# A change to a kernel

A Trainium2 kernel in raw Bass. Each change is traced through the code before it is run; then its result is given, and at the end why.

## The inputs

From the reference program:

~~~python
D_MODEL = 1024
BATCH = 1
SEQ = 128
DEPTH = 1
DEC_BATCH = 1
DEC_SEQ = 1024
PAST_LEN = 128
GRID_W = 64
HEAD_DIM = 64
ATTN_WIDTH = D_MODEL // 2
N_HEADS = ATTN_WIDTH // HEAD_DIM
N_KV_HEADS = max(N_HEADS // 4, 1)
Q_PER_KV = N_HEADS // N_KV_HEADS
KV_WIDTH = N_KV_HEADS * HEAD_DIM
CONV_WIDTH = D_MODEL - ATTN_WIDTH
CONV_K = 3
WINDOW = 128
BLOCK = 128
ROPE_BASE = 10000.0
AXIS_DIM = HEAD_DIM // 2
N_FREQ = AXIS_DIM // 2
N_GROUPS = 4
EXPERTS_PER_GROUP = 8
N_EXPERTS = N_GROUPS * EXPERTS_PER_GROUP
TOP_K = 2
D_EXPERT = D_MODEL // 4
IN_WIDTH = ATTN_WIDTH + 2 * KV_WIDTH + 3 * CONV_WIDTH
EPS = 1e-6
NEG = -1e30
SCALE = HEAD_DIM ** -0.5
kernel_name = "hybrid_swa_shortconv_hmoe_diffusion_step"
_drawn_inputs = setup_inputs
def setup_inputs(seed: int = 0) -> dict:
    key = jax.random.key(seed)
    ks = jax.random.split(key, 32)
    f32 = jnp.float32
    def nrm(k, shape, scale):
        return jax.random.normal(k, shape, f32) * scale
    L, D = DEPTH, D_MODEL
    return {
        "x_prompt": nrm(ks[0], (BATCH, SEQ, D), 1.0),
        "x_sample": nrm(ks[1], (DEC_BATCH, DEC_SEQ, D), 1.0),
        "cache_k": nrm(ks[2], (DEC_BATCH, DEPTH, PAST_LEN, N_KV_HEADS, HEAD_DIM), 1.0),
        "cache_v": nrm(ks[3], (DEC_BATCH, DEPTH, PAST_LEN, N_KV_HEADS, HEAD_DIM), 1.0),
        "c": nrm(ks[4], (DEC_BATCH, D), 1.0),
        "c_ctx": nrm(ks[5], (D,), 1.0),
        "w_mod": nrm(ks[6], (L, D, 6 * D), 0.5 * D ** -0.5),
        "b_mod": nrm(ks[7], (L, 6 * D), 0.02),
        "norm1_g": 1.0 + nrm(ks[8], (L, D), 0.02),
        "w_in": nrm(ks[9], (L, D, IN_WIDTH), D ** -0.5),
        "conv_w": nrm(ks[10], (L, CONV_K, CONV_WIDTH), CONV_K ** -0.5),
        "conv_b": nrm(ks[11], (L, CONV_WIDTH), 0.02),
        "sink": nrm(ks[12], (L, N_HEADS), 0.5),
        "attn_out_g": 1.0 + nrm(ks[13], (L, ATTN_WIDTH), 0.02),
        "conv_out_g": 1.0 + nrm(ks[14], (L, CONV_WIDTH), 0.02),
        "w_o": nrm(ks[15], (L, ATTN_WIDTH + CONV_WIDTH, D), (ATTN_WIDTH + CONV_WIDTH) ** -0.5),
        "norm2_g": 1.0 + nrm(ks[16], (L, D), 0.02),
        "w_coarse": nrm(ks[17], (L, D, N_GROUPS), D ** -0.5),
        "b_coarse": nrm(ks[18], (L, N_GROUPS), 0.01),
        "w_fine": nrm(ks[19], (L, D, N_EXPERTS), D ** -0.5),
        "b_fine": nrm(ks[20], (L, N_EXPERTS), 0.01),
        "w_gate": nrm(ks[21], (L, N_EXPERTS, D, D_EXPERT), D ** -0.5),
        "w_up": nrm(ks[22], (L, N_EXPERTS, D, D_EXPERT), D ** -0.5),
        "w_down": nrm(ks[23], (L, N_EXPERTS, D_EXPERT, D), D_EXPERT ** -0.5),
        "final_g": 1.0 + nrm(ks[24], (D,), 0.02),
    }
def setup_inputs(seed=0):
    import zlib
    import numpy as np
    out = dict(_drawn_inputs(seed))
    spreads = {}
    factors = {'norm1_g': 3.063,
     'conv_b': 8.0,
     'sink': 64.0,
     'attn_out_g': 8.0,
     'conv_out_g': 5.815,
     'norm2_g': 3.738,
     'b_coarse': 6.193,
     'b_fine': 8.0,
     'final_g': 8.106,
     'cache_k': 8.0,
     'cache_v': 8.0}
    for name, (base, spread) in spreads.items():
        noise = np.random.default_rng([zlib.crc32(name.encode()), seed]).standard_normal(out[name].shape)
        drawn = base * np.exp(spread * noise) if base else spread * noise
        out[name] = __import__('jax').numpy.asarray(drawn.astype(out[name].dtype))
    for name, factor in factors.items():
        out[name] = (out[name] * factor).astype(out[name].dtype)
    return out
~~~

## The kernel

This version passes the check below. Parts that the changes do not touch are left out, as marked.

~~~python
import concourse.bass as bass
from concourse import mybir
from contextlib import ExitStack
import numpy as np
P = 128
D = 1024
KD = D // P
N_LAT, N_CTX = 1024, 128
T = N_LAT + N_CTX
NT = T // P
NB = N_LAT // P
HD = 64
# ... lines 13 to 16 left out
GROUPS, PER_GROUP = 4, 8
NE = GROUPS * PER_GROUP
TOPK = 2
FE = 256
NROUTE = GROUPS + NE
# ... lines 22 to 26 left out
NEG = -1e30
# ... lines 28 to 34 left out
def build(nc, a):
    F32, F32R = mybir.dt.float32, mybir.dt.float32r
    I32, U32 = mybir.dt.int32, mybir.dt.uint32
    ACT, ALU = mybir.ActivationFunctionType, mybir.AluOpType
    AX = mybir.AxisListType.X
# ... lines 40 to 47 left out
    class Chain:
        def __init__(self, eng, name):
            self.eng, self.sem, self.count = eng, sem(name), 0
        def link(self, ins):
            ins.then_inc(self.sem, 1)
            self.count = self.count + 1
            self.eng.wait_ge(self.sem, self.count)
    def spread(ap, n):
        return ap.unsqueeze(2).to_broadcast([ap.shape[0], ap.shape[1], n])
    def at(ap, start, n):
        return ap[:, start:start + n] if isinstance(start, int) else ap[:, ds(start, n)]
    def raw(ap):
        return ap.bitcast(F32)
    h2_rows = nc.dram_tensor("h2_rows", (T, D), F32, kind="Internal").ap()
# ... lines 62 to 64 left out
    mod_g2 = nc.dram_tensor("mod_g2", (1, 2 * D), F32, kind="Internal").ap()
    with root:
        sb = allocator(root)
        PS = root.enter_context(nc.psum_tensor("PS", [P, 8, 512], F32))
        ident = sb("ident", [P, P])
# ... lines 70 to 72 left out
        logits = sb("logits", [P, NT, NROUTE])
        before = sb("before", [P, P])
        row_id = sb("row_id", [P, TOPK, NT])
        slot_id = sb("slot_id", [P, P])
        er = sb("er", [P, 2, NE])
        ones = sb("ones", [P, P])
        eps_col = sb("eps_col", [P, 1])
        chain = Chain(None, "s_chain")
# ... lines 81 to 85 left out
        cat = sb24("cat", [P, KD, T])
        HALF, FC = KD // 2 * 2 * FE, FE // P
# ... lines 88 to 90 left out
        with ExitStack() as same:
            gu_lo, w_d = expert_weights(same)
# ... lines 93 to 98 left out
        with ExitStack() as same:
            w_gu = allocator(same)("w_gu", [P, 3, 2, HALF])
# ... lines 101 to 163 left out
        s_proj = sem("s_proj")
# ... lines 165 to 170 left out
        s_tap = sem("s_tap")
# ... lines 172 to 192 left out
        s_wolo = sem("s_wolo")
# ... lines 194 to 202 left out
        with ExitStack() as st:
# ... lines 204 to 408 left out
            def att_scalar(act):
# ... lines 410 to 423 left out
                def high(n):
                    act.wait_ge(s_wi[n % 2], 16 * (n // 2 + 1))
                    act.wait_ge(s_proj, n - 1)
                    act.activation(w_hi[n % 2][:], w_raw[n % 2][:], ACT.Copy).then_inc(s_whi, 1)
# ... lines 428 to 517 left out
                def weigh(m, v):
                    b, slot, q = m // QG, 2 * (m % QG) + v, 2 * m + v
                    wide = chunks_of(b) * P
                    act.wait_ge(s_masked, q + 1)
                    if q == 0:
                        act.wait_ge(s_proj, IN_CHUNKS)
                    if q >= 4:
                        act.wait_ge(s_pT, q - 3)
                    act.activation(probs[q % 4][:, 0:wide + 1], scores[:, slot, 0:wide + 1],
                                   ACT.Exp, bias=neg_max[:, slot:slot + 1], scale=-1.0,
                                   accum_out=total[:, b % 2, slot:slot + 1]).then_inc(s_exp, 1)
# ... lines 529 to 555 left out
            def att_vector(dve):
# ... lines 557 to 715 left out
                turn = chain
# ... lines 717 to 803 left out
                for s in range(0, NSTEP + 6, 2):
# ... lines 805 to 823 left out
                    if s == NSTEP - 4:
                        dve.wait_ge(s_chi, 1)
                        dve.tensor_tensor(cat_lo[0][:], tile(cat, 0), raw(cat_hi[0][:]),
                                          ALU.subtract).then_inc(s_clo, 1)
                    if s % QG == 0 and s >= 2 * QG:
                        out(s // QG - 2)
            def att_tensor(pe):
                def turn(t):
                    pe.wait_ge(s_xn, t + 1)
                    if EARLY > t >= 2:
                        pe.wait_ge(s_keptd if t % 2 else s_kept, t // 2)
                    if t > EARLY:
                        pe.wait_ge(s_kept if t % 2 else s_keptd, 5 if t % 2 else 3)
                    cols = xn[t % 2][:].rearrange("p (q k) -> p k q", k=KD)
                    for k in range(KD):
                        last = pe.transpose(
                            PS[:, turn_banks(t)[k // 4], (k % 4) * P:(k % 4 + 1) * P],
                            cols[:, k, :], ident[:])
                    last.then_inc(s_xT, 1)
# ... lines 843 to 934 left out
                def turn_keys():
# ... lines 936 to 939 left out
                    pe.transpose(PS[:, 6, P:2 * P], ck_raw, ident[:]).then_inc(s_turned, 1)
# ... lines 941 to 985 left out
                def turn(m, v):
                    q = 2 * m + v
                    if m == 0:
                        pe.wait_ge(s_raw, 6)
                    pe.wait_ge(s_norm, q + 1)
                    if m:
                        pe.wait_ge(s_pTs[v], m)
                    for c in range(chunks_of(m // QG)):
                        last = pe.transpose(PS[:, 4 + v, c * P:(c + 1) * P],
                                            probs[q % 4][:, 1 + c * P:1 + (c + 1) * P],
                                            ident[:])
                    last.then_inc(s_pT, 1)
# ... lines 998 to 1051 left out
        s_rows = [sem(f"s_rows{c}") for c in range(2)]
# ... lines 1053 to 1060 left out
        s_main = sem("s_main")
        s_att = sem("s_att")
        s_comb = sem("s_comb")
        s_gm = sem("s_gm")
        s_x2 = sem("s_x2")
        s_xsq = sem("s_xsq")
        s_xstd = sem("s_xstd")
        s_xr = sem("s_xr")
        s_h2a = sem("s_h2a")
        s_cols, cols_base = s_table, 48
        s_prep, prep_base = s_turned, 4
        s_xg, xg_base = s_sinkcol, 2
        s_h2 = sem("s_h2")
        s_h2out = [sem(f"s_h2out{i}") for i in range(2)]
        s_h2last = sem("s_h2last")
# ... lines 1076 to 1081 stand in the diff
        s_both = sem("s_both")
        s_prefix = sem("s_prefix")
        s_within = sem("s_within")
# ... lines 1085 to 1087 left out
        s_count = sem("s_count")
# ... lines 1089 to 1093 left out
        s_gatesum = sem("s_gatesum")
        s_gx = [sem(f"s_gx{i}") for i in range(3)]
        s_zero = sem("s_zero")
        s_hi = sem("s_hi")
        s_lo = sem("s_lo")
# ... lines 1099 to 1103 left out
        entry = sb45("entry", [P, TOPK, NT, 2, NE])
# ... lines 1105 to 1110 left out
        count = sb45("count", [P, 1], I32)
        with ExitStack() as st:
            sb4 = allocator(st, "right")
# ... lines 1114 to 1116 left out
            with ExitStack() as same:
                allocator(same, "right")("below_gu_hi", [P, 6 * D])
                gu_hi0 = allocator(same, "right")("gu_hi0", [P, 2, HALF], F32R)
            rows = sb4("rows", [P, 2, 3, D])
# ... lines 1121 to 1123 left out
            xt = [sb4(f"xt{i}", [P, D]) for i in range(2)]
            h2_0 = sb4("h2_0", [P, D])
            csq = sb4("csq", [P, KD, P])
            h2 = [h2_0, sb4("h2_1", [P, D])]
            h2T = sb4("h2T", [P, KD, P])
            w_rt = sb4("w_rt", [P, KD, P // 2])
            b_rt = sb4("b_rt", [P, NROUTE])
            att = sb4("att", [P, D])
            mix = sb4("mix", [P, D])
            gstd = sb4("gstd", [P, 2])
            grs = sb4("grs", [P, 2])
# ... lines 1135 to 1140 stand in the diff
            ci = sb4("ci", [P, 3, GROUPS])
            fm = sb4("fm", [P, 3, NE])
            eq = sb4("eq", [P, TOPK, 3, NE])
            oh = sb4("oh", [P, TOPK, NT, NE])
            both = sb4("both", [P, NT, NE])
            run = sb4("run", [P, NT + 1, NE])
            near = sb4("near", [P, TOPK, 5, P])
            tot = sb4("tot", [P, NE])
            no_slot = sb4("no_slot", [P, NE])
            countf = sb4("countf", [P, 1])
            w_gain = sb4("w_gain", [P, KD, P // 2])
            gain_col = sb4("gain_col", [P, KD])
# ... lines 1153 to 1159 stand in the diff
            GROUP_TILES = [(0, 2), (2, 2), (4, 2), (6, 3)]
            PLACE_AT = [0, 2, 0, 2]
            ATT_BANKS, CONV_BANKS = PS[:, 0:2, :], PS[:, 2:4, :]
            HALF_COLS = [slice(0, 512), slice(512, 1024)]
            HALF_CHUNKS = [slice(0, KD // 2), slice(KD // 2, KD)]
            halves = (lambda ap: ap.rearrange("p (a n) -> p a n", a=2))
            def tile(ap, t):
                return ap[:, :, t * P:(t + 1) * P]
            def chunks(ap):
                return ap.rearrange("p (k n) -> p k n", n=P)
            def mix_sync(sp):
                def load_gu(n, h):
                    sp.dma_start(w_gu[:, n % 3, h, :], a["w_gu"][n, h]
                                 ).then_inc(s_wgu[n % 3][h], 16)
                def load_d(n):
                    sp.dma_start(w_d[:, n % 3, :], a["w_down"][n]).then_inc(s_wd[n % 3], 16)
                def load(t):
                    if t >= 2:
                        sp.wait_ge(s_x2, t - 1)
                    sp.dma_start(xt[t % 2][:], a["x_all"][:, t, :]).then_inc(s_xt[t % 2], 16)
                def store(t):
                    sp.wait_ge(s_h2, t + 1)
                    sp.dma_start(h2_rows[t * P:(t + 1) * P, :], h2[t % 2][:]
                                 ).then_inc(s_h2out[t % 2], 16)
                def spread_rows(c):
                    sp.dma_start(rows[:, c, :, :].rearrange("p v n -> p (v n)"),
                                 mod_rows[c:c + 1, 0:3 * D].to_broadcast([P, 3 * D])
                                 ).then_inc(s_rows[c], 16)
# ... lines 1188 to 1194 left out
                sp.dma_start(row_id[:], a["row_id"]).then_inc(s_p5, 16)
                sp.dma_start(slot_id[:], a["slot_id"]).then_inc(s_p5, 16)
                sp.wait_ge(s_pv, NB)
                sp.dma_start(b_rt[:], a["b_route"].to_broadcast([P, NROUTE])).then_inc(s_p4, 16)
# ... lines 1199 to 1208 left out
                load_d(2)
                for t in range(LAST):
# ... lines 1211 to 1224 stand in the diff
                    four = csq[:].rearrange("p (g c) n -> p g c n", g=2)
                    pool.tensor_tensor(four[:, :, 0:2, :], four[:, :, 0:2, :],
# ... lines 1227 to 1235 left out
                pool.tensor_tensor(shift_T, ones[:].unsqueeze(1).to_broadcast([P, KD, P]),
                                   spread(shift_col[:], P), ALU.mult).then_inc(s_prep, 1)
                for t in range(1, NT):
                    fold_squares(t)
# ... lines 1240 to 1253 stand in the diff
                pool.wait_ge(s_h2out[1], 16 * 4)
                pool.wait_ge(s_tab, 2)
                for n in range(3):
                    pool.indirect_dma_start(
                        out=xrows[:, n, :], out_offset=None, in_=h2_rows,
                        in_offset=bass.IndirectOffsetOnAxis(tabg[:, n:n + 1].bitcast(U32), 0),
                        bounds_check=T - 1, oob_is_err=False).then_inc(s_gx[n], 16)
            def mix_scalar(act):
                def prepare(t):
                    act.wait_ge(s_o, t + 1)
                    act.activation(csq[:], tile(cat, t), ACT.Square).then_inc(s_csq, 1)
                    if t > 1:
                        prepare_high(t)
                def prepare_high(t):
                    act.activation(cat_hi[t % 2][:], tile(cat, t), ACT.Copy).then_inc(s_chi, 1)
# ... lines 1269 to 1274 left out
                def exps_coarse(b):
                    t0, n = GROUP_TILES[b]
                    act.wait_ge(s_rdve, 2 * b + 1)
                    act.activation(ce[:, t0:t0 + n, :], ce[:, t0:t0 + n, :], ACT.Exp
                                   ).then_inc(s_rexp, 1)
                def exps_fine(b):
                    t0, n = GROUP_TILES[b]
                    act.wait_ge(s_rdve, 2 * b + 2)
# ... lines 1283 to 1293 left out
                def body(t):
# ... lines 1295 to 1297 left out
                    act.wait_ge(s_main, t + 1)
                    act.wait_ge(s_grs, t + 1)
                    if t:
                        act.wait_ge(s_comb, t)
                    act.activation(halves(att[:]), ATT_BANKS, ACT.Copy,
                                   scale=grs[:, 0:1]).then_inc(s_att, 1)
                    act.wait_ge(s_x2, t + 1)
                    if t:
                        act.wait_ge(s_xr, t)
                    act.activation(chunks(att[:]), tile(cat, t), ACT.Square,
                                   accum_out=xss[:, 0:1]).then_inc(s_xsq, 1)
# ... lines 1309 to 1315 left out
                def last_att(i):
                    act.wait_ge(s_main, NT + i)
                    act.wait_ge(s_grs, NT)
                    act.wait_ge(s_comb, LAST)
                    act.activation(att[:, HALF_COLS[i]], PS[:, i, :], ACT.Copy,
                                   scale=grs[:, 0:1]).then_inc(s_att, 1)
                def last_square(i):
                    act.wait_ge(s_x2, NT + i)
                    act.wait_ge(s_xr, LAST)
# ... lines 1325 to 1327 left out
                def last_turned():
                    act.wait_ge(s_h2T, NT)
                    act.wait_ge(s_route, LAST)
                    act.activation(h2T[:, HALF_CHUNKS[0], :].rearrange("p k n -> p (k n)"),
                                   PS[:, 4, :], ACT.Copy).then_inc(s_h2Tc, 1)
                def high(h):
                    act.wait_ge(s_wgu[0][h], 16)
                    act.activation(gu_hi0[:, h, :], w_gu[:, 0, h, :], ACT.Copy).then_inc(s_hi, 1)
# ... lines 1336 to 1341 left out
                turned(LAST - 1)
                last_square(0)
                last_att(1)
                last_turned()
                last_square(1)
# ... lines 1347 to 1354 stand in the diff
                chain.eng = dve
                link = chain.link
                def low(t):
                    dve.wait_ge(s_chi, t + 1)
                    if t >= 2:
                        dve.wait_ge(s_main, t - 1)
                    dve.tensor_tensor(cat_lo[t % 2][:], tile(cat, t), raw(cat_hi[t % 2][:]),
                                      ALU.subtract).then_inc(s_clo, 1)
                def group_rs(t):
                    dve.wait_ge(s_gstd, t + 1)
                    if t:
                        dve.wait_ge(s_comb, t)
                    dve.reciprocal(grs[:], gstd[:]).then_inc(s_grs, 1)
                def combine(t, c, n, conv, cols, ks):
                    dve.wait_ge(s_att, n + 1)
                    if n:
                        dve.wait_ge(s_x2, n)
                    dve.scalar_tensor_tensor(conv[0], conv[1], grs[:, 1:2], conv[2],
                                             ALU.mult, ALU.add).then_inc(s_comb, 1)
                    dve.wait_ge(s_comb, n + 1)
                    dve.wait_ge(s_rows[c], 16)
# ... lines 1376 to 1379 left out
                    dve.tensor_tensor(tile(cat, t)[:, ks, :], chunks(mix[:, cols]),
                                      chunks(xt[t % 2][:, cols]), ALU.add).then_inc(s_x2, 1)
                def modulate(t, c, n, cols, ks):
                    dve.wait_ge(s_xr, t + 1)
# ... lines 1384 to 1387 left out
                    dve.tensor_tensor(h2[t % 2][:, cols], h2[t % 2][:, cols], rows[:, c, 1, cols],
                                      ALU.add).then_inc(s_h2, 1)
                def reciprocal_root(t):
                    dve.wait_ge(s_xstd, t + 1)
                    dve.reciprocal(xss[:, 2:3], xss[:, 1:2]).then_inc(s_xr, 1)
# ... lines 1393 to 1407 left out
                def logit(t, bank):
# ... lines 1409 to 1412 left out
                    dve.tensor_tensor(logits[:, t:t + 1, :], PS[:, bank:bank + 1, 0:NROUTE],
                                      b_rt[:].unsqueeze(1), ALU.add).then_inc(s_logit, 1)
                def rep(row, n):
                    return row.unsqueeze(1).to_broadcast([P, n, row.shape[1]])
                def lowest(out, values, best, numbers, t0, n, scratch):
                    if n == 1:
                        link(dve.scalar_tensor_tensor(scratch, values, best[:, t0:t0 + 1],
                                                      rep(numbers, 1), ALU.is_equal, ALU.mult))
                    else:
                        link(dve.tensor_tensor(scratch, values, spread(best[:, t0:t0 + n],
                                                                       numbers.shape[1]),
# ... lines 1424 to 1430 stand in the diff
                    coarse, fine = logits[:, tiles, 0:GROUPS], logits[:, tiles, GROUPS:]
                    f, q = fm[:, 0:n, :], eq[:, 0, 0:n, :]
                    link(dve.tensor_reduce(cmax[:, tiles], coarse, AX, ALU.max))
                    dve.tensor_tensor(ce[:, tiles, :], coarse, spread(cmax[:, tiles], GROUPS),
                                      ALU.subtract).then_inc(s_rdve, 1)
                    lowest(grp, coarse, cmax, erm[:, 0, 0:GROUPS], t0, n, ci[:, 0:n, :])
# ... lines 1437 to 1444 stand in the diff
                        link(dve.tensor_tensor(oh[:, k, tiles, :], rep(erm[:, 0, :], n),
                                               spread(e01[:, tiles], NE), ALU.is_equal))
                        if k == 0:
                            link(dve.scalar_tensor_tensor(f, oh[:, 0, tiles, :], 2 * NEG, f,
                                                          ALU.mult, ALU.add))
                    dve.tensor_tensor(both[:, tiles, :], oh[:, 0, tiles, :], oh[:, 1, tiles, :],
                                      ALU.add).then_inc(s_both, 1)
                    dve.tensor_tensor(v1[:, tiles], v1[:, tiles], v0[:, tiles], ALU.subtract
                                      ).then_inc(s_rdve, 1)
                    link(dve.tensor_tensor(
                        entry[:, :, tiles, 0, :], oh[:, :, tiles, :],
                        row_id[:, :, tiles].unsqueeze(3).to_broadcast([P, TOPK, n, NE]), ALU.mult))
                def counted(t0, n, totals):
                    for i in range(n):
                        link(dve.tensor_tensor(run[:, t0 + i + 1, :], run[:, t0 + i, :],
                                               totals[:, i * NE:(i + 1) * NE], ALU.add))
                def own_slot(t0, n, within):
                    q = eq[:, :, 0:n, :]
# ... lines 1463 to 1478 stand in the diff
                    link(dve.tensor_reduce(csum[:, tiles], ce[:, tiles, :], AX, ALU.add))
                    link(dve.scalar_tensor_tensor(csum[:, tiles], ex[:, tiles], 1.0, csum[:, tiles],
                                                  ALU.add, ALU.mult))
                    link(dve.reciprocal(gates[:, 0, tiles], csum[:, tiles]))
                    link(dve.tensor_tensor(gates[:, 1, tiles], gates[:, 0, tiles], ex[:, tiles],
                                           ALU.mult))
                    link(dve.tensor_tensor(
                        entry[:, :, tiles, 1, :], oh[:, :, tiles, :],
                        gates[:, :, tiles].unsqueeze(3).to_broadcast([P, TOPK, n, NE]), ALU.mult))
                    dve.sem_inc(s_gate, 1)
                def place(b):
                    t0, n = GROUP_TILES[b]
                    at0 = PLACE_AT[b]
                    dve.tensor_tensor(
                        near[:, :, at0:at0 + n, :],
                        slot_id[:].unsqueeze(1).unsqueeze(1).to_broadcast([P, TOPK, n, P]),
                        slotf[:, :, t0:t0 + n].unsqueeze(3).to_broadcast([P, TOPK, n, P]),
                        ALU.is_equal).then_inc(s_match, 1)
# ... lines 1497 to 1505 left out
                def meanwhile(t):
                    if t == 2:
                        dve.wait_ge(s_p5, 64)
                        link(dve.tensor_scalar(erm[:], er[:], 64.0, None, ALU.subtract))
                        link(dve.memset(run[:, 0, :], 0.0))
                    if t in (2, 4, 6):
                        if t >= 4:
                            add_table((t - 4) // 2)
                        choose(t // 2 - 1)
                    if t in (3, 5):
# ... lines 1516 to 1525 stand in the diff
                def last_combine(i):
                    combine(LAST, 1, LAST + i,
# ... lines 1528 to 1535 stand in the diff
                last_combine(1)
                dve.wait_ge(s_h2T, NT + 1)
                dve.wait_ge(s_route, LAST)
# ... lines 1539 to 1560 stand in the diff
                dve.tensor_scalar(no_slot[:], tot[:], 0.0, float(BIG), ALU.is_equal, ALU.mult
                                  ).then_inc(s_empty, 1)
                dve.wait_ge(s_empty, 1)
                dve.scalar_tensor_tensor(tab[:], tot[:], -1.0, no_slot[:], ALU.add, ALU.add
                                         ).then_inc(s_tab, 1)
                dve.wait_ge(s_tab, 1)
# ... lines 1567 to 1584 stand in the diff
                    pe.wait_ge(s_clo, t + 1)
                    if t:
                        pe.wait_ge(s_att, t)
                if n == 0 and g == 1 and t:
                    pe.wait_ge(s_comb, t)
                if t == 0:
                    pe.wait_ge(s_masked, 2 * NT * QG - 2 + 2 * g)
                o = PS[:, 2 * g + n, :]
                for k in range(4 * g, 4 * g + 4):
                    wh = wo_hi[:, k, n * 512:n * 512 + 512]
                    wl = wo_lo[:, k, n * 512:n * 512 + 512]
                    pe.matmul(o, cat_hi[b][:, k, :], wh, start=k % 4 == 0, stop=False)
                    pe.matmul(o, cat_hi[b][:, k, :], wl, start=False, stop=False)
# ... lines 1598 to 1603 stand in the diff
                if t:
                    pe.wait_ge(s_gstd, t)
                for g in range(2):
                    last = pe.matmul(PS[:, 6 if t else 7, g * P:(g + 1) * P], csq[:, 4 * g, :],
                                     ones[:],
# ... lines 1609 to 1615 stand in the diff
                                turn(t - 1)
                            main_group(pe, t, n, g)
                        if t == 1 and n == 0:
# ... lines 1619 to 1624 left out
                def turn(t):
                    pe.wait_ge(s_h2, t + 1)
                    if t:
                        pe.wait_ge(s_h2Tc, t)
                    turn_chunks(t, range(KD))
# ... lines 1630 to 1634 left out
                def turn_last(i):
                    pe.wait_ge(s_x2, NT + i)
# ... lines 1637 to 1640 left out
                def route(t):
                    pe.wait_ge(s_h2Tc, t + 1)
                    last = route_chunks(PS[:, 7, 0:P // 2], h2T, w_rt)
                    if t == 1:
                        pe.wait_ge(s_prep, prep_base + 1)
                        last = route_chunks(PS[:, 7, BIAS:BIAS + P // 2], shift_T, w_rt)
                    last.then_inc(s_route, 1)
                def prefix(b):
                    t0, n = GROUP_TILES[b]
                    pe.wait_ge(s_both, b + 1)
# ... lines 1651 to 1655 left out
                def placed(o, b, part, first=True, final=True):
                    t0, n = GROUP_TILES[b]
                    pe.wait_ge(s_match, b + 1)
                    for k in range(TOPK):
                        for i in range(n):
                            last = pe.matmul(
                                o, near[:, k, PLACE_AT[b] + i, :],
                                entry[:, k, t0 + i, part, :].rearrange("p a e -> p (a e)"),
                                start=first and k == 0 and i == 0,
                                stop=final and k == TOPK - 1 and i == n - 1)
                    return last
# ... lines 1667 to 1672 stand in the diff
                    if 0 < t < LAST:
                        square_sums(pe, t + 1)
                    if t >= 2:
                        pe.wait_ge(s_logit, t - 1)
# ... lines 1677 to 1690 left out
                        route(t - 1)
                for t in range(NT):
# ... lines 1693 to 1710 stand in the diff
                pe.matmul(PS[:, 0, 0:3 * NE], before[:], three, start=True, stop=False)
                pe.matmul(by_tile, ident[:], run[:, 6:7, :].to_broadcast([P, 3, NE]),
                          start=False, stop=False)
                pe.matmul(by_tile[:, 1:3, :], ones[:], both[:, 6:7, :].to_broadcast([P, 2, NE]),
# ... lines 1715 to 1720 left out
                placed(PS[:, 1, 0:NE], 3, slice(0, 1), first=False).then_inc(s_tabps, 1)
# ... lines 1722 to 1724 left out
                placed(PS[:, 2, 0:NE], 3, slice(1, 2), first=False).then_inc(s_gatesum, 1)
# ... lines 1726 to 1728 left out
        s_g2row = sem("s_g2row")
# ... lines 1730 to 1743 left out
        s_dhi, dhi_base = s_exp, 2 * NSTEP
        s_dlo, dlo_base = s_masked, 2 * NSTEP
        s_down = sem("s_down")
        s_y = sem("s_y")
        s_out = [sem(f"s_out{i}") for i in range(2)]
        s_lasthalf, lasthalf_base = s_wolo, 2 * KD
        s_lastbias, lastbias_base = s_within, len(GROUP_TILES) - 1
        s_downfirst, downfirst_base = s_rexp, 2 * len(GROUP_TILES)
        s_yfirst, yfirst_base = s_rdve, 2 * len(GROUP_TILES)
        s_shift = sem("s_shift")
        s_odone = sem("s_odone")
        s_oid = sem("s_oid")
        s_ogate = sem("s_ogate")
        s_yt, yt_base = [*s_xload, s_mod_bias, s_cvec, s_ident, *s_rows], 16
# ... lines 1758 to 1777 left out
        RING, HIGHS = 7, 4
        GU_LAP = len(range(0, 2 * NE, RING))
        s_half = [*(s for pair in s_wgu for s in pair), s_xt[0], s_xt[1]]
# ... lines 1781 to 1784 left out
        with ExitStack() as st:
# ... lines 1786 to 1790 left out
            g2row = sb6("g2row", [P, D])
# ... lines 1792 to 1815 left out
            def raw_half(i):
                s = i % RING
                return w_gu[:, s // 2, s % 2, :] if s < 6 else [gu_raw6][s - 6][:]
# ... lines 1819 to 1823 left out
            def loaded_half(eng, i):
                eng.wait_ge(s_half[i % RING], half_base[i % RING] + 16 * (i // RING + 1))
            def held_rows(t):
                return xT_lo[:, 1, t, :] if t < KD else xT_hi[:, 1, 0, :]
            def tiles(row):
                return row.unsqueeze(1).to_broadcast([P, NT, row.shape[1]])
            def overflow(eng, one_round):
                eng.wait_ge(s_count, 1)
# ... lines 1832 to 1848 left out
            with nc.Block() as block:
                @block.sync
                def _(sp):
# ... lines 1852 to 1854 left out
                    def load_half(i):
                        sp.dma_start(raw_half(i), a["w_gu"][i // 2, i % 2]
# ... lines 1857 to 1868 stand in the diff
                                sp.wait_ge(s_gu, i + 1)
                                load_half(i + RING)
# ... lines 1871 to 1874 left out
                    sp.dma_start(fg, a["final_g"].to_broadcast([P, D])).then_inc(s_p7, 16)
# ... lines 1876 to 1891 left out
                    for i, t in enumerate(ORDER):
# ... lines 1893 to 1902 left out
                        sp.dma_start(yt[:, ROOM[t], :, :].rearrange("p k n -> p (k n)"),
                                     y_rows[2 * t * P:2 * (t + 1) * P, :].rearrange(
                                         "(p k) n -> p (k n)", k=TOPK)).then_inc(s_yt[t], 16)
# ... lines 1906 to 1920 left out
                def _(pool):
# ... lines 1922 to 1931 left out
                    def gather(n):
                        if n >= 3:
                            pool.wait_ge(s_turnx, n - 2)
                        pool.indirect_dma_start(
                            out=xrows[:, n % 3, :], out_offset=None, in_=h2_rows,
                            in_offset=bass.IndirectOffsetOnAxis(tabg[:, n:n + 1].bitcast(U32), 0),
                            bounds_check=T - 1, oob_is_err=False).then_inc(s_gx[n % 3], 16)
# ... lines 1939 to 1959 left out
                    def one_round(r):
                        pool.wait_ge(s_tab, 4 * r + 8)
                        pool.sem_inc(s_pass, 1)
                        def one_expert(e, m):
# ... lines 1964 to 1967 left out
                            pool.indirect_dma_start(
                                out=xrows[:, 0, :], out_offset=None, in_=h2_rows,
                                in_offset=bass.IndirectOffsetOnAxis(oid[:, 0:1].bitcast(U32), 0),
                                bounds_check=T - 1, oob_is_err=False).then_inc(s_gx[0], 16)
# ... lines 1972 to 1993 left out
                def _(act):
# ... lines 1995 to 1997 left out
                    def high(n, h):
                        i = 2 * n + h
                        loaded_half(act, i)
                        if i >= HIGHS:
                            act.wait_ge(s_gu, i - HIGHS + 1)
                        act.activation(high_half(i), raw_half(i), ACT.Copy).then_inc(s_hi, 1)
# ... lines 2004 to 2050 left out
                    act.wait_ge(s_g2row, 16)
# ... lines 2052 to 2127 left out
                def _(dve):
# ... lines 2129 to 2132 left out
                    link = chain.link
                    def low(n, h):
                        dve.wait_ge(s_hi, 2 * n + h + 1)
                        i = 2 * n + h
                        dve.tensor_tensor(low_half(i), raw_half(i), raw(high_half(i)), ALU.subtract
                                          ).then_inc(s_lo, 1)
                    def xlow(n):
                        dve.wait_ge(s_xhi, n + 1)
                        dve.tensor_tensor(banked(xT_lo[:, n % 2, :, :]), PS[:, 3:5, :],
                                          banked(raw(xT_hi[:, n % 2, :, :])),
                                          ALU.subtract).then_inc(s_xlo, 1)
# ... lines 2144 to 2164 left out
                    def place(k):
                        return dve.tensor_tensor(
                            match[:, k, :, :], tiles(slot_id[:]), spread(slotf[:, k, :], P),
                            ALU.is_equal).then_inc(s_match, 1)
# ... lines 2169 to 2529 left out
def kernel(**inputs):
# ... lines 2531 to 2533 left out
    def cols(v, n=P):
# ... lines 2535 to 2563 left out
    free, before, after = np.zeros((P, P)), np.where(m >= q, 0, NEG), np.where(m <= q, 0, NEG)
# ... lines 2565 to 2569 left out
    row_id = ((np.arange(NT)[None, None, :] * P + np.arange(P)[:, None, None]) * TOPK
              + np.arange(TOPK)[None, :, None] + 1).astype(f)
    slot_id = np.tile(np.arange(P, dtype=f), (P, 1))
    w_gu = np.concatenate([x["w_gate"][0].reshape(NE, P, KD, FE),
                           x["w_up"][0].reshape(NE, P, KD, FE)], axis=3)
    w_gu = w_gu.reshape(NE, P, 2, KD * FE).transpose(0, 2, 1, 3)
# ... lines 2576 to 2605 left out
~~~

## The check

Each version is built for the chip and then run in the instruction-level simulator with its race detector on. The run must end, and the outputs must be finite and agree with the reference within bounds. A version can fail by a data race, a semaphore race, a deadlock, NaN or inf, wrong values, a read of memory that it has not written, or a refusal by the build. The simulator fills memory that was never written with NaN and refuses most reads of bytes that still belong to an earlier tile.

## Change 1, to the kernel above

~~~diff
--- before.py
+++ after.py
@@ -1076,6 +1076,7 @@
         s_h2T = sem("s_h2T")
         s_h2Tc = sem("s_h2Tc")
         s_route = sem("s_route")
+        s_upper, upper_base = s_wolo, 2 * KD
         s_logit = sem("s_logit")
         s_rexp = sem("s_rexp")
         s_rdve = sem("s_rdve")
@@ -1135,6 +1136,10 @@
             xss = sb4("xss", [P, 5])
             unread = sb4("unread", [P, 1])
             erm = sb4("erm", [P, 2, NE])
+            kept = sb4("kept", [P, 2, NE])
+            best = sb4("best", [P, 3, 8])
+            best_at = sb4("best_at", [P, 3, 8], U32)
+            first_two = sb4("first_two", [P, 3, TOPK])
             cmax, csum, grp, v0, v1, ex, e01 = [sb4(f"per_tile{i}", [P, NT]) for i in range(7)]
             gates = sb4("gates", [P, TOPK, NT])
             ce = sb4("ce", [P, NT, GROUPS])
@@ -1153,7 +1158,7 @@
             shift_col = sb4("shift_col", [P, KD])
             rbias = sb4("rbias", [P, NROUTE])
             shift_T = near[:].rearrange("p a b n -> p (a b) n")[:, 0:KD, :]
-            gain_diag = xt[1][:].rearrange("p (k n) -> p k n", n=P)
+            gained_rows = xt[1]
             TABLE, WITHIN, TOTALS, BIAS = 2 * NE, 4 * NE, 7 * NE, 12 * NE
             LAST = NT - 1
             PLACED = 4
@@ -1211,14 +1216,23 @@
                     if t + 2 < NT:
                         load(t + 2)
                     store(t)
-                sp.wait_ge(s_main, NT + 1)
-                for n in range(2):
+                sp.wait_ge(s_upper, upper_base + 1)
+                for n in (0, 2):
                     load_gu(n, 0)
                     load_gu(n, 1)
+                sp.wait_ge(s_main, NT + 1)
+                load_gu(1, 0)
+                load_gu(1, 1)
                 load_d(0)
-                load_gu(2, 0)
-                load_gu(2, 1)
+                sp.wait_ge(s_h2, NT + 1)
+                sp.dma_start(h2_rows[LAST * P:NT * P, :], h2[LAST % 2][:]
+                             ).then_inc(s_h2last, 16)
+                sp.dma_start(g2row[:], mod_g2[:, 0:D].to_broadcast([P, D])
+                             ).then_inc(s_g2row, 16)
                 load_d(1)
+                for i in range(6, RING):
+                    sp.dma_start(raw_half(i), a["w_gu"][i // 2, i % 2]
+                                 ).then_inc(s_half[i % RING], 16)
             def mix_gpsimd(pool):
                 def fold_squares(t):
                     pool.wait_ge(s_csq, t + 1)
@@ -1240,14 +1254,14 @@
                     if t == 3:
                         pool.tensor_tensor(w_gain[:], w_rt[:], spread(gain_col[:], P // 2),
                                            ALU.mult).then_inc(s_prep, 1)
-                pool.wait_ge(s_x2, LAST)
-                pool.tensor_tensor(gain_diag, ident[:].unsqueeze(1).to_broadcast([P, KD, P]),
-                                   spread(gain_col[:], P), ALU.mult).then_inc(s_prep, 1)
                 pool.wait_ge(s_h2, LAST)
                 pool.memset(xrows[:], 0.0).then_inc(s_xclear, 1)
-                pool.wait_ge(s_h2, NT + 1)
-                pool.dma_start(h2_rows[LAST * P:NT * P, :], h2[LAST % 2][:]
-                               ).then_inc(s_h2last, 16)
+                pool.wait_ge(s_rows[1], 16)
+                for i, cols in enumerate(HALF_COLS):
+                    pool.wait_ge(s_x2, NT + i)
+                    pool.tensor_tensor(chunks(gained_rows[:, cols]),
+                                       tile(cat, LAST)[:, HALF_CHUNKS[i], :],
+                                       chunks(rows[:, 1, 2, cols]), ALU.mult).then_inc(s_xg, 1)
                 pool.wait_ge(s_xclear, 1)
                 pool.wait_ge(s_h2last, 16)
                 pool.wait_ge(s_h2out[0], 16 * 4)
@@ -1347,8 +1361,8 @@
                 act.wait_ge(s_xsq, NT + 1)
                 act.wait_ge(s_bias, 1)
                 root(xss[:, 4:5], xss[:, 3:4], LAST)
+                high(0)
                 exps_coarse(3)
-                high(0)
                 high(1)
                 exps_fine(3)
             def mix_vector(dve):
@@ -1424,7 +1438,43 @@
                                                ALU.is_equal))
                         link(dve.tensor_tensor(scratch, scratch, rep(numbers, n), ALU.mult))
                     link(dve.tensor_reduce(out[:, t0:t0 + n], scratch, AX, ALU.min))
-                def choose(b, amid=None):
+                def passed(ins):
+                    ins.then_inc(chain.sem, 1)
+                    chain.count = chain.count + 1
+                def choose_by_index(b):
+                    t0, n = GROUP_TILES[b]
+                    dve.wait_ge(s_logit, t0 + n)
+                    tiles = slice(t0, t0 + n)
+                    coarse, fine = logits[:, tiles, 0:GROUPS], logits[:, tiles, GROUPS:]
+                    f = fm[:, 0:n, :]
+                    link(dve.tensor_reduce(cmax[:, tiles], coarse, AX, ALU.max))
+                    dve.tensor_tensor(ce[:, tiles, :], coarse, spread(cmax[:, tiles], GROUPS),
+                                      ALU.subtract).then_inc(s_rdve, 1)
+                    lowest(grp, coarse, cmax, erm[:, 0, 0:GROUPS], t0, n, ci[:, 0:n, :])
+                    link(dve.tensor_tensor(f, rep(erm[:, 1, :], n), spread(grp[:, tiles], NE),
+                                           ALU.not_equal))
+                    link(dve.scalar_tensor_tensor(f, f, NEG, fine, ALU.mult, ALU.add))
+                    for i in range(n):
+                        passed(dve.max(out=best[:, i, :], in_=f[:, i, :]))
+                    dve.wait_ge(chain.sem, chain.count)
+                    for i in range(n):
+                        passed(dve.max_index(out=best_at[:, i, :], in_max=best[:, i, :],
+                                             in_values=f[:, i, :]))
+                    dve.wait_ge(chain.sem, chain.count)
+                    link(dve.tensor_copy(first_two[:, 0:n, :], best_at[:, 0:n, 0:TOPK]))
+                    link(dve.tensor_tensor(
+                        oh[:, :, tiles, :],
+                        er[:, 0, :].unsqueeze(1).unsqueeze(1).to_broadcast([P, TOPK, n, NE]),
+                        first_two[:, 0:n, :].rearrange("p t k -> p k t").unsqueeze(3).to_broadcast(
+                            [P, TOPK, n, NE]), ALU.is_equal))
+                    dve.tensor_tensor(both[:, tiles, :], oh[:, 0, tiles, :], oh[:, 1, tiles, :],
+                                      ALU.add).then_inc(s_both, 1)
+                    dve.tensor_tensor(v1[:, tiles], best[:, 0:n, 1], best[:, 0:n, 0], ALU.subtract
+                                      ).then_inc(s_rdve, 1)
+                    link(dve.tensor_tensor(
+                        entry[:, :, tiles, 0, :], oh[:, :, tiles, :],
+                        row_id[:, :, tiles].unsqueeze(3).to_broadcast([P, TOPK, n, NE]), ALU.mult))
+                def choose(b):
                     t0, n = GROUP_TILES[b]
                     dve.wait_ge(s_logit, t0 + n)
                     tiles = slice(t0, t0 + n)
@@ -1437,8 +1487,6 @@
                     link(dve.tensor_tensor(f, rep(erm[:, 1, :], n), spread(grp[:, tiles], NE),
                                            ALU.not_equal))
                     link(dve.scalar_tensor_tensor(f, f, NEG, fine, ALU.mult, ALU.add))
-                    if amid is not None:
-                        amid()
                     for k, v in enumerate([v0, v1]):
                         link(dve.tensor_reduce(v[:, tiles], f, AX, ALU.max))
                         lowest(e01, f, v, erm[:, 0, :], t0, n, q)
@@ -1463,16 +1511,18 @@
                     link(dve.tensor_tensor(q, within.unsqueeze(1).to_broadcast([P, TOPK, n, NE]),
                                            oh[:, :, t0:t0 + n, :], ALU.mult))
                     link(dve.tensor_reduce(slotf[:, :, t0:t0 + n], q, AX, ALU.add))
-                def slots(b):
+                def positions(b, f):
                     t0, n = GROUP_TILES[b]
                     dve.wait_ge(s_prefix, b + 1)
                     counted(t0, n, PS[:, 7, TOTALS:TOTALS + n * NE])
-                    f = fm[:, 0:n, :]
                     link(dve.tensor_tensor(
                         f, PS[:, 7, WITHIN:WITHIN + n * NE].rearrange("p (t e) -> p t e", e=NE),
                         run[:, t0:t0 + n, :], ALU.add))
                     dve.sem_inc(s_within, 1)
-                    own_slot(t0, n, f)
+                def slots(b):
+                    t0, n = GROUP_TILES[b]
+                    positions(b, fm[:, 0:n, :])
+                    own_slot(t0, n, fm[:, 0:n, :])
                 def weigh(t0, n, b):
                     tiles = slice(t0, t0 + n)
                     dve.wait_ge(s_rexp, 2 * (b + 1))
@@ -1516,10 +1566,12 @@
                         slots((t - 3) // 2)
                         weigh(t - 3, 2, (t - 3) // 2)
                         place((t - 3) // 2)
-                def low_weights(h):
+                def low_weights(h, cols):
                     dve.wait_ge(s_hi, h + 1)
-                    dve.tensor_tensor(gu_lo[:, 0, h, :], w_gu[:, 0, h, :], raw(gu_hi0[:, h, :]),
-                                      ALU.subtract).then_inc(s_lo, 1)
+                    part = dve.tensor_tensor(gu_lo[:, 0, h, cols], w_gu[:, 0, h, cols],
+                                             raw(gu_hi0[:, h, cols]), ALU.subtract)
+                    if cols.stop == HALF:
+                        part.then_inc(s_lo, 1)
                 group_rs(0)
                 for t in range(LAST):
                     body(t)
@@ -1528,8 +1580,7 @@
                             (mix[:, HALF_COLS[i]], PS[:, 2 + i, :], att[:, HALF_COLS[i]]),
                             HALF_COLS[i], HALF_CHUNKS[i])
                 last_combine(0)
-                slots(2)
-                weigh(4, 2, 2)
+                positions(2, kept[:])
                 dve.wait_ge(s_xsq, NT)
                 dve.tensor_scalar(xss[:, 4:5], xss[:, 0:1], 1.0 / D, float(EPS),
                                   ALU.mult, ALU.add).then_inc(s_bias, 1)
@@ -1539,22 +1590,27 @@
                 dve.tensor_copy(h2T[:, HALF_CHUNKS[1], :].rearrange("p k n -> p (k n)"),
                                 PS[:, 5, :]).then_inc(s_h2Tc, 1)
                 reciprocal_root(LAST)
+                dve.wait_ge(s_xr, NT)
+                for i, cols in enumerate(HALF_COLS):
+                    dve.wait_ge(s_xg, xg_base + i + 1)
+                    dve.scalar_tensor_tensor(h2[LAST % 2][:, cols], gained_rows[:, cols],
+                                             xss[:, 2:3], rows[:, 1, 1, cols],
+                                             ALU.mult, ALU.add).then_inc(s_h2, 1)
                 logit(LAST - 1, 7)
-                place(2)
                 dve.wait_ge(s_route, NT)
-                dve.wait_ge(s_xr, NT)
                 dve.scalar_tensor_tensor(logits[:, LAST, :], PS[:, 6, 0:NROUTE], xss[:, 2:3], rbias[:],
                                          ALU.mult, ALU.add).then_inc(s_logit, 1)
-                def last_rows():
-                    dve.wait_ge(s_xg, xg_base + 1)
-                    for i, cols in enumerate(HALF_COLS):
-                        dve.scalar_tensor_tensor(h2[LAST % 2][:, cols], PS[:, 4 + i, :],
-                                                 xss[:, 2:3], rows[:, 1, 1, cols],
-                                                 ALU.mult, ALU.add).then_inc(s_h2, 1)
-                choose(3, last_rows)
+                choose_by_index(3)
+                own_slot(4, 2, kept[:])
+                place(2)
+                quarters = [slice(i * HALF // 4, (i + 1) * HALF // 4) for i in range(4)]
                 dve.wait_ge(s_prefix, 4)
                 own_slot(6, 3, PS[:, 0, 0:3 * NE].rearrange("p (t e) -> p t e", e=NE))
                 place(3)
+                counted(6, 3, PS[:, 0, 3 * NE:6 * NE])
+                link(dve.tensor_reduce(countf[:], run[:, NT, :], AX, ALU.max))
+                dve.tensor_copy(count[:], countf[:]).then_inc(s_count, 1)
+                low_weights(0, quarters[0])
                 dve.wait_ge(s_tabread, 2)
                 dve.wait_ge(s_tabps, 3)
                 link(dve.tensor_tensor(tot[:], PS[:, 1, 0:NE], tabacc[:, 0:NE], ALU.add))
@@ -1567,18 +1623,17 @@
                 dve.tensor_scalar(tabg[:], tab[:], 1, None, ALU.logical_shift_right
                                   ).then_inc(s_tab, 1)
                 weigh(6, 3, 3)
-                low_weights(0)
-                counted(6, 3, PS[:, 0, 3 * NE:6 * NE])
-                link(dve.tensor_reduce(countf[:], run[:, NT, :], AX, ALU.max))
-                dve.tensor_copy(count[:], countf[:]).then_inc(s_count, 1)
+                weigh(4, 2, 2)
+                for cols in quarters[1:]:
+                    low_weights(0, cols)
                 dve.tensor_scalar(no_ctx[:], tot[:], float(TOPK * N_LAT), None, ALU.is_le)
                 dve.tensor_scalar(of_ctx[:], tot[:], float(TOPK * N_LAT), None, ALU.is_gt
                                   ).then_inc(s_tab, 1)
+                low_weights(1, slice(0, HALF))
                 dve.wait_ge(s_count, 1)
                 dve.wait_ge(s_gatesum, 1)
                 dve.tensor_tensor(gtab[:], PS[:, 2, 0:NE], tabacc[:, NE:2 * NE], ALU.add
                                   ).then_inc(s_tab, 1)
-                low_weights(1)
             def main_group(pe, t, n, g):
                 b = t % 2
                 if n == 0 and g == 0:
@@ -1598,6 +1653,7 @@
                     last = pe.matmul(o, cat_lo[b][:, k, :], wh, start=False, stop=k % 4 == 3)
                 if g == 1 and (n == 1 or t == LAST):
                     last.then_inc(s_main, 1)
+                return last
             def square_sums(pe, t):
                 pe.wait_ge(s_folded, 2 * t + 2)
                 pe.wait_ge(s_o, NB + min(t, 1))
@@ -1609,7 +1665,16 @@
                                      start=True, stop=True)
                 last.then_inc(s_sums, 1)
             def mix_tensor(pe):
+                def last_main():
+                    main_group(pe, LAST, 0, 0)
+                    main_group(pe, LAST, 1, 0).then_inc(s_upper, 1)
+                    main_group(pe, LAST, 0, 1)
+                    turn(LAST - 1)
+                    main_group(pe, LAST, 1, 1)
                 def main(t):
+                    if t == LAST:
+                        last_main()
+                        return
                     for n in range(2):
                         for g in range(2):
                             if n == 1 and g == 1:
@@ -1667,6 +1732,9 @@
                 def keep_busy(count, bank):
                     for i in range(count):
                         pe.matmul(PS[:, bank, :], ident[:], cat[:, 0:4, 0:P], start=True, stop=True)
+                def keep_busy_shortly(count, bank):
+                    for i in range(count):
+                        pe.matmul(PS[:, bank, 0:P], ident[:], ident[:], start=True, stop=True)
                 def body(t):
                     if t:
                         main(t)
@@ -1693,18 +1761,16 @@
                     body(t)
                 turn_last(0)
                 pe.wait_ge(s_comb, NT)
-                keep_busy(1, 0)
+                keep_busy_shortly(2, 0)
                 turn_last(1)
+                pe.wait_ge(s_comb, NT + 1)
+                keep_busy_shortly(3, 3)
                 pe.wait_ge(s_gstd, NT)
-                pe.wait_ge(s_prep, prep_base + 3)
+                pe.wait_ge(s_prep, prep_base + 2)
                 pe.wait_ge(s_h2Tc, NT + 1)
                 route_chunks(PS[:, 6, 0:P // 2], h2T, w_gain).then_inc(s_route, 1)
-                for k in range(KD):
-                    last = pe.matmul(PS[:, 4 + k // 4, (k % 4) * P:(k % 4 + 1) * P], h2T[:, k, :],
-                                     gain_diag[:, k, :], start=True, stop=True)
-                last.then_inc(s_xg, 1)
-                pe.wait_ge(s_comb, NT + 1)
-                keep_busy(6, 3)
+                keep_busy(4, 3)
+                keep_busy_shortly(2, 3)
                 pe.wait_ge(s_both, 4)
                 three = both[:, 6:9, :].rearrange("p t e -> p (t e)")
                 by_tile = PS[:, 0, 0:3 * NE].rearrange("p (t e) -> p t e", e=NE)
@@ -1857,12 +1923,6 @@
                                      ).then_inc(s_half[i % RING], 16)
                     def load_d(n):
                         sp.dma_start(w_d[:, n % 3, :], a["w_down"][n]).then_inc(s_wd[n % 3], 16)
-                    sp.wait_ge(s_gx[0], 16)
-                    for i in range(6, RING):
-                        load_half(i)
-                    sp.wait_ge(s_gx[1], 16)
-                    sp.dma_start(g2row[:], mod_g2[:, 0:D].to_broadcast([P, D])
-                                 ).then_inc(s_g2row, 16)
                     for n in range(NE):
                         for i in (2 * n, 2 * n + 1):
                             if i + RING < 2 * NE:
~~~

### Trace

1. The diff in order.
- `s_upper, upper_base = s_wolo, 2 * KD` is a new alias of an old semaphore.
- `kept`, `best`, `best_at` and `first_two` are new buffers, about 520 bytes per partition. `gain_diag` goes, and `xt[1]` becomes `gained_rows`.
- SP loads halves of experts 0 and 2 after `s_upper`, then expert 1 after `s_main`. It then stores the last h2 rows, `g2row` and ring half 6.
- Pool drops `gain_diag` and the last store. It multiplies x2 by the gain row, with two `s_xg` increments.
- ACT moves `high(0)` before `exps_coarse(3)`.
- DVE gets `choose_by_index`, `positions`, h2 from SBUF, a new order of weigh and place, and `low_weights` in quarters.
- PE gets `last_main`, short fillers, no gain_diag matmuls, and `prep_base + 2`.
- The expert block loses its waits on `s_gx[0]` and `s_gx[1]` with the two loads they guarded.

2. Names of later scope. `mix_sync` now uses `g2row`, `s_g2row`, `RING`, `raw_half` and `s_half`, which are defined below it. They are closures of `build`. The calls are not printed, but `s_yfirst` and the single `nc.Block()` after the sb6 allocations suggest the calls sit in that block. No fault is shown.

3. The last product on PE. Calls are (n=0,g=0), (1,0) with `s_upper`, (0,1), `turn(7)`, then (1,1). With t = LAST, g=1 increments `s_main` at both n, so NT + 1 = 10 is reached: 8 for t = 0..7, then 2. Group g=0 reads `k` 0..3 of wo_hi and wo_lo. Is the memory of w_gu slots 0 and 2 free by then? A slot is 2·2048·4 = 16384 bytes, and chunks 0..3 of a [8,1024] fp32 weight are also 16384 bytes. Slots 0 and 2 would match the upper chunks of hi and lo if the weights lie end to end. The wo allocation is left out, so this is plausible rather than closed.

4. The count of h2. Bodies 0..7 give 8 increments, and the new loop gives 2, so `sp.wait_ge(s_h2, NT + 1)` meets 10. DVE waits `xg_base + i + 1` = 3, then 4. Pool increments `s_xg` after `s_x2` reaches 9, then 10. Pool first waits `s_h2` at LAST = 8, which the bodies reach. No cycle arises. The last x tile sits in `xt[0]` because 8 % 2 is 0, and `xt[1]` was last read by the combine of tile 7. The Pool write waits `s_x2` at 9, which is later on the DVE. Pool operands are SBUF only. The value is x2·gain·rstd + shift, the same formula as before.

5. Does h2[0] get overwritten while the store of tile 6 reads it? The new DVE write has no printed wait on `s_h2out[0]`; the removed `last_rows` had none either. Lines 1384 to 1387, 1393 to 1407 and 1637 to 1640 are left out, so the ordering line cannot be checked.

6. `s_prep`: shift_T gives 5 and w_gain gives 6. The PE waits `prep_base + 2` = 6, which agrees with the removal of the third increment.

7. `choose_by_index(3)`: n is 3, `best[:, i, :]` has 8 values, and `max_index` returns 8 U32 indices. `passed` increments three times and one wait covers all of them. The indices are copied to float and compared with `er[:, 0, :]`, while `erm` is `er` − 64; row 0 holds expert numbers. The difference best1 − best0 matches the old v1 − v0. `s_both` gets its fourth increment, and `s_rdve` gets two. Row order in `oh` is k, t, e, and the rearranged view is k, t. This holds.

8. `positions(2, kept[:])` reads bank 7 and increments `s_within` to 3. `fm` is overwritten by the choice, but `kept` is not. `own_slot(4, 2, kept[:])` runs afterwards with `eq` free. `place(2)` is the third `s_match`, before the DVE wait on `s_prefix` 4. PE placements of group 2 therefore cannot block DVE from reaching it.

9. Weigh order. `weigh(6, 3, 3)` now increments `s_gate` to 3, and `weigh(4, 2, 2)` to 4. A PE wait of 3 before placing gates of group 2 would now be met by group 3's increment. The lines 1722 to 1724 are left out. One wait at 4 for both would be safe.

10. Fillers. `keep_busy_shortly(2, 0)` follows `s_comb` NT, after ACT's copy of bank 0. The fill of bank 3 follows `s_comb` NT + 1. Bank conflicts, which the Trainium skill's PSUM page makes an error for two engines on one bank and quadrant, are avoided here. Banks 4 and 5 lose their late DVE readers.

11. `low_weights`: the quarters are 512 columns. Only the one with `cols.stop == HALF` increments `s_lo`, so half 0 gives 1 and half 1 gives 2. The values agree.

12. The early loads. `raw_half(6)` and `g2row` belong to sb6, whose storage follows the release of sb4. Formerly the loads waited for the first gathers, which follow `s_tab` 2 and so most of the DVE tail. Now they wait only on `s_h2` at 10, when `fm`, `eq`, `near`, `oh` and `entry` are still in use. Whether the addresses meet is decided by lines 1786 to 1815, most of which are omitted. An overlap would be a data race.

13. The alias. `s_upper` raises `s_wolo` from 2·KD = 16 to 17. Printed unchanged below is `s_lasthalf, lasthalf_base = s_wolo, 2 * KD`. Is that base still right? No printed line clears the semaphore, and the diff changes no lasthalf use. A wait at `lasthalf_base + 1` = 17 is therefore met by the PE's increment in the last mix tile, long before the last half is done. Compare `lastbias_base`, which is `len(GROUP_TILES) - 1` = 3 and agrees with the `s_within` total. So bases of this list are meant to be full prior totals, and this one is now one short. The uses are left out, but a consumer waiting on the first lasthalf increment is released with nothing ordering it after its producer.

14. What kind of failure follows? The stale increment is ordered far ahead, so the wait is surely met by one increment rather than by a contest. The consumer's accesses are then unordered against the producer's, which is a data race. A semaphore race is the second possibility, and wrong values come after both.

15. Forecast: the reused `s_wolo` base is the strongest fault, with the early sb6 loads and the swapped `s_gate` order as possible others. All three end in unordered accesses. A data race is expected, unless lasthalf is used in a way that tolerates the extra count.

Verdict before the run: it fails with a data race (chance of passing: 27 in 100).

### Result

The version failed with a data race.

~~~text
RaceCondition: Single-core race (core 0)
READ(PS) without proper synchronization with prior op WRITE(PS) which is DVE instruction #1002, but this READ is only synchronized with DVE instructions through #998.
Prior Instruction I-4833 : DVE TensorTensor wait:S[s_proj]>=27 out=[dt.float32@PS_set+512:[[4096, 128], [1, 512]]] in=[dt.float32@PS_set+512:[[4096, 128], [1, 512]], dt.float32@yt_set+14848:[[18432, 128], [1, 512]]] op=AluOpType.add  update:S[s_wolo]++1
Current Instruction I-4835 : DVE TensorTensor wait:S[s_wolo]>=17 out=[dt.float32@PS_set+512:[[4096, 128], [1, 512]]] in=[dt.float32@PS_set+512:[[4096, 128], [1, 512]], dt.float32@yt_set+15872:[[18432, 128], [1, 512]]] op=AluOpType.add  update:S[s_tap]++1
~~~

## Trying a fix

Step 13 found it. I-4835 waits `s_wolo` >= 17, which the PE's `s_upper` increment already supplies, so the increment from I-4833 is never awaited: synchronization reaches DVE #998, while the write is #1002. `lasthalf_base` must count that extra increment.

~~~diff
--- before.py
+++ after.py
@@ -1813,5 +1813,5 @@
         s_y = sem("s_y")
         s_out = [sem(f"s_out{i}") for i in range(2)]
-        s_lasthalf, lasthalf_base = s_wolo, 2 * KD
+        s_lasthalf, lasthalf_base = s_wolo, 2 * KD + 1
         s_lastbias, lastbias_base = s_within, len(GROUP_TILES) - 1
         s_downfirst, downfirst_base = s_rexp, 2 * len(GROUP_TILES)
~~~

With the base at 17, the wait before I-4835 becomes 18, which only the increment of I-4833 can complete after the 16 early ones and the PE's one. Every wait that uses `lasthalf_base` moves along, and no sum falls short. The remaining risk is a left-out literal count on `s_wolo`, or a later fault that this stop hid; the mix phase before it ran without a report. Chance of passing: 88 in 100.

The patched version passed the check.

The run confirms the recount: with the base one higher, no race is reported and the sums stay enough. It does not test the left-out uses of `lasthalf_base` one by one, and the patched version was not run on a chip. The patch cures the fault, adds no order beyond the edge that was lost, and gives up nothing of the change. The other place to mend is the alias `s_upper`, which could move to another old semaphore that no later alias uses.

## Why change 1 failed

A wait for at least a count orders its reader after a producer only if the count cannot be reached without that producer. Before the change nothing raised `s_wolo` between its early total and the last half, so the first wait of the alias needed the first increment of the last half. The new PE increment took that place.

On a chip: the VectorE page says the DRAIN does not make a same-engine read after write safe, and measured stale tail columns between two consecutive ops. No DVE operation stands between these two, only the wait; the page says one intervening op removes the stale read, and here there is none. Harm here is therefore possible but not settled; not run.

The trace in hindsight. Step 13 decided it, and step 14 drew the data race correctly. One number is false: step 1 gives the new buffers as about 520 bytes per partition, but `kept`, `best`, `best_at` and `first_two` take 256 + 96 + 96 + 24 = 472. Step 1 also says that SP stores `g2row` and ring half 6, but both are loads. Step 7's three `passed` increments and one wait are those of each of its two loops. Nothing rested on these.

The patched version keeps the early sb6 loads of step 12, the `s_gate` order of step 9, the late names of step 2, the wo slots of step 3 and the write of `h2[0]` without a printed `s_h2out[0]` wait of step 5. All rested on left-out lines, and the pass settles them for the checker only. Step 13 inferred the uses of lasthalf, also left out; the message and the pass bear that out.

To carry over. When a change adds increments to a semaphore that is used elsewhere, recount the waits on it, the start value of every later alias included. An increment that a wait did not count can let it pass before its producer, unless that increment is ordered after the wait or after the increments that the wait counted.
